# Interleaving the layer-1 norm with the MLA input projections by K quarters, moving the query projection to other PSUM banks, and splitting the first weight tiles piecewise

A Trainium2 kernel in Tile, reviewed for correctness before it was run.

## The reference

~~~python
import jax, jax.numpy as jnp
from jax import lax
import numpy as np
D_MODEL = 2048
BATCH = 1
SEQ = 256
DEPTH = 2
N_EVEN = (DEPTH + 1) // 2
N_ODD = DEPTH // 2
EPS = 1e-6
D_FF = 4 * D_MODEL
GROUP_DIM = 128
D_A = D_MODEL // 2
D_B = D_MODEL - D_A
N_A_GROUPS = D_A // GROUP_DIM
CHUNK = 128
CONV_WIDTH = 31
D_AB_IN = 2 * D_A + 2 * D_B
N_HEADS = 16
Q_RANK = 512
KV_RANK = 512
NOPE_DIM = 128
ROPE_DIM = 64
V_DIM = 128
QK_DIM = NOPE_DIM + ROPE_DIM
D_MLA_IN = Q_RANK + KV_RANK + ROPE_DIM
ROPE_THETA = 10000.0
Q_BLOCK = 128
ATTN_SCALE = QK_DIM ** -0.5
kernel_name = "hybrid_sgu_conv_mla_adaln_trunk"
def _rms(x, g):
    xf = x.astype(jnp.float32)
    y = xf * lax.rsqrt(jnp.mean(xf * xf, axis=-1, keepdims=True) + EPS)
    return (y * g.astype(jnp.float32)).astype(x.dtype)
def _layernorm(x, g, b):
    xf = x.astype(jnp.float32)
    mu = jnp.mean(xf, axis=-1, keepdims=True)
    var = jnp.mean(jnp.square(xf - mu), axis=-1, keepdims=True)
    y = (xf - mu) * lax.rsqrt(var + EPS)
    return (y * g.astype(jnp.float32) + b.astype(jnp.float32)).astype(x.dtype)
def _modulate(h, shift, scale):
    return h * (1 + scale[:, None, :]) + shift[:, None, :]
def _spatial_gating(u, v, v_norm_g, w_s, b_s):
    bsz, s, _ = u.shape
    shp = (bsz, s // CHUNK, CHUNK, N_A_GROUPS, GROUP_DIM)
    v = _rms(v.reshape(shp), v_norm_g)
    mask = jnp.tril(jnp.ones((CHUNK, CHUNK), dtype=w_s.dtype))
    mixed = jnp.einsum('gts,bnsgd->bntgd', w_s * mask, v) + b_s.T[None, None, :, :, None]
    return (u.reshape(shp) * mixed).reshape(bsz, s, D_A)
def _conformer_conv(a, g, conv_w, conv_b, ln_g, ln_b):
    y = a * jax.nn.sigmoid(g)
    y = lax.conv_general_dilated(y, conv_w[:, None, :], window_strides=(1,),
                                 padding=[(CONV_WIDTH - 1, 0)],
                                 dimension_numbers=('NWC', 'WIO', 'NWC'),
                                 feature_group_count=D_B) + conv_b
    return jax.nn.silu(_layernorm(y, ln_g, ln_b))
def _even_mixer(h, w_in, sgu_norm_g, sgu_w, sgu_b, conv_w, conv_b, ln_g, ln_b, w_out):
    proj = h @ w_in
    u, v, a, g = jnp.split(proj, [D_A, 2 * D_A, 2 * D_A + D_B], axis=-1)
    out_a = _spatial_gating(jax.nn.gelu(u), jax.nn.gelu(v), sgu_norm_g, sgu_w, sgu_b)
    out_b = _conformer_conv(a, g, conv_w, conv_b, ln_g, ln_b)
    return jnp.concatenate([out_a, out_b], axis=-1) @ w_out
def _rope_tables(s):
    pos = jnp.arange(s, dtype=jnp.float32)
    inv = ROPE_THETA ** (-jnp.arange(0, ROPE_DIM, 2, dtype=jnp.float32) / ROPE_DIM)
    ang = pos[:, None] * inv[None, :]
    return jnp.cos(ang), jnp.sin(ang)
def _apply_rope(x, cos, sin):
    xf = x.astype(jnp.float32)
    x1, x2 = jnp.split(xf, 2, axis=-1)
    return jnp.concatenate([x1 * cos - x2 * sin, x1 * sin + x2 * cos], axis=-1).astype(x.dtype)
def _segment_head_norm(t, g):
    return jnp.concatenate([_rms(t[..., :NOPE_DIM], g[:NOPE_DIM]),
                            _rms(t[..., NOPE_DIM:], g[NOPE_DIM:])], axis=-1)
def _block_causal_attention(q_nope, q_rope, k_nope, k_rope, v):
    s = q_nope.shape[1]
    outs = []
    for i in range(s // Q_BLOCK):
        q0, q1 = i * Q_BLOCK, (i + 1) * Q_BLOCK
        sc = (jnp.einsum('bqhd,bkhd->bhqk', q_nope[:, q0:q1], k_nope[:, :q1])
              + jnp.einsum('bqhr,bkr->bhqk', q_rope[:, q0:q1], k_rope[:, :q1]))
        sc = sc.astype(jnp.float32) * ATTN_SCALE
        qi = q0 + jnp.arange(Q_BLOCK)
        ki = jnp.arange(q1)
        sc = jnp.where(ki[None, :] <= qi[:, None], sc, -jnp.inf)
        p = jax.nn.softmax(sc, axis=-1).astype(v.dtype)
        outs.append(jnp.einsum('bhqk,bkhd->bqhd', p, v[:, :q1]))
    return jnp.concatenate(outs, axis=1)
def _mla_mixer(h, w_in, q_norm_g, kv_norm_g, w_uq, w_ukv, q_head_g, k_head_g, w_out):
    bsz, s, _ = h.shape
    proj = h @ w_in
    c_q, c_kv, k_rope = jnp.split(proj, [Q_RANK, Q_RANK + KV_RANK], axis=-1)
    q = (_rms(c_q, q_norm_g) @ w_uq).reshape(bsz, s, N_HEADS, QK_DIM)
    kv = (_rms(c_kv, kv_norm_g) @ w_ukv).reshape(bsz, s, N_HEADS, NOPE_DIM + V_DIM)
    k_nope, v = jnp.split(kv, [NOPE_DIM], axis=-1)
    q = _segment_head_norm(q, q_head_g)
    k_nope = _rms(k_nope, k_head_g[:NOPE_DIM])
    k_rope = _rms(k_rope, k_head_g[NOPE_DIM:])
    cos, sin = _rope_tables(s)
    q_rope = _apply_rope(q[..., NOPE_DIM:], cos[:, None, :], sin[:, None, :])
    k_rope = _apply_rope(k_rope, cos, sin)
    o = _block_causal_attention(q[..., :NOPE_DIM], q_rope, k_nope, k_rope, v)
    return o.reshape(bsz, s, N_HEADS * V_DIM) @ w_out
def setup_inputs(seed: int = 0) -> dict:
    key = jax.random.key(seed)
    ks = jax.random.split(key, 32)
    f = jnp.float32
    nrm = lambda k, shp, sc: jax.random.normal(k, shp, f) * sc
    d = D_MODEL
    return {
        "x": nrm(ks[0], (BATCH, SEQ, d), 1.0),
        "c": nrm(ks[1], (BATCH, d), 1.0),
        "norm1_g": 1.0 + nrm(ks[2], (DEPTH, d), 0.02),
        "norm2_g": 1.0 + nrm(ks[3], (DEPTH, d), 0.02),
        "ada_w": nrm(ks[4], (DEPTH, d, 6 * d), 0.5 * d ** -0.5),
        "ada_b": nrm(ks[5], (DEPTH, 6 * d), 0.01),
        "mlp_w1": nrm(ks[6], (DEPTH, d, D_FF), d ** -0.5),
        "mlp_w2": nrm(ks[7], (DEPTH, D_FF, d), D_FF ** -0.5),
        "ab_w_in": nrm(ks[8], (N_EVEN, d, D_AB_IN), d ** -0.5),
        "sgu_norm_g": 1.0 + nrm(ks[9], (N_EVEN, N_A_GROUPS, GROUP_DIM), 0.02),
        "sgu_w": nrm(ks[10], (N_EVEN, N_A_GROUPS, CHUNK, CHUNK), CHUNK ** -0.5),
        "sgu_b": 1.0 + nrm(ks[11], (N_EVEN, N_A_GROUPS, CHUNK), 0.02),
        "conv_w": nrm(ks[12], (N_EVEN, CONV_WIDTH, D_B), CONV_WIDTH ** -0.5),
        "conv_b": nrm(ks[13], (N_EVEN, D_B), 0.01),
        "conv_ln_g": 1.0 + nrm(ks[14], (N_EVEN, D_B), 0.02),
        "conv_ln_b": nrm(ks[15], (N_EVEN, D_B), 0.01),
        "ab_w_out": nrm(ks[16], (N_EVEN, D_A + D_B, d), (D_A + D_B) ** -0.5),
        "mla_w_in": nrm(ks[17], (N_ODD, d, D_MLA_IN), d ** -0.5),
        "mla_q_norm_g": 1.0 + nrm(ks[18], (N_ODD, Q_RANK), 0.02),
        "mla_kv_norm_g": 1.0 + nrm(ks[19], (N_ODD, KV_RANK), 0.02),
        "mla_w_uq": nrm(ks[20], (N_ODD, Q_RANK, N_HEADS * QK_DIM), Q_RANK ** -0.5),
        "mla_w_ukv": nrm(ks[21], (N_ODD, KV_RANK, N_HEADS * (NOPE_DIM + V_DIM)), KV_RANK ** -0.5),
        "mla_q_head_g": 1.0 + nrm(ks[22], (N_ODD, QK_DIM), 0.02),
        "mla_k_head_g": 1.0 + nrm(ks[23], (N_ODD, QK_DIM), 0.02),
        "mla_w_out": nrm(ks[24], (N_ODD, N_HEADS * V_DIM, d), (N_HEADS * V_DIM) ** -0.5),
    }
def reference(x, c, norm1_g, norm2_g, ada_w, ada_b, mlp_w1, mlp_w2,
              ab_w_in, sgu_norm_g, sgu_w, sgu_b, conv_w, conv_b, conv_ln_g, conv_ln_b, ab_w_out,
              mla_w_in, mla_q_norm_g, mla_kv_norm_g, mla_w_uq, mla_w_ukv,
              mla_q_head_g, mla_k_head_g, mla_w_out):
    c_act = jax.nn.silu(c.astype(x.dtype))
    for l in range(DEPTH):
        mod = c_act @ ada_w[l] + ada_b[l]
        shift1, scale1, gate1, shift2, scale2, gate2 = jnp.split(mod, 6, axis=-1)
        h = _modulate(_rms(x, norm1_g[l]), shift1, scale1)
        if l % 2 == 0:
            e = l // 2
            mix = _even_mixer(h, ab_w_in[e], sgu_norm_g[e], sgu_w[e], sgu_b[e], conv_w[e],
                              conv_b[e], conv_ln_g[e], conv_ln_b[e], ab_w_out[e])
        else:
            o = l // 2
            mix = _mla_mixer(h, mla_w_in[o], mla_q_norm_g[o], mla_kv_norm_g[o], mla_w_uq[o],
                             mla_w_ukv[o], mla_q_head_g[o], mla_k_head_g[o], mla_w_out[o])
        x = x + gate1[:, None, :] * mix
        h = _modulate(_rms(x, norm2_g[l]), shift2, scale2)
        x = x + gate2[:, None, :] * (jnp.square(jax.nn.relu(h @ mlp_w1[l])) @ mlp_w2[l])
    return x
_drawn_inputs = setup_inputs
def setup_inputs(seed=0):
    import zlib
    import numpy as np
    out = dict(_drawn_inputs(seed))
    spreads = {}
    factors = {'norm1_g': 8.0,
     'norm2_g': 4.595,
     'sgu_norm_g': 24.179,
     'sgu_b': 8.0,
     'conv_b': 64.0,
     'conv_ln_g': 64.0,
     'conv_ln_b': 64.0,
     'mla_q_norm_g': 30.126,
     'mla_kv_norm_g': 34.966,
     'mla_q_head_g': 31.25,
     'mla_k_head_g': 27.158}
    for name, (base, spread) in spreads.items():
        noise = np.random.default_rng([zlib.crc32(name.encode()), seed]).standard_normal(out[name].shape)
        drawn = base * np.exp(spread * noise) if base else spread * noise
        out[name] = __import__('jax').numpy.asarray(drawn.astype(out[name].dtype))
    for name, factor in factors.items():
        out[name] = (out[name] * factor).astype(out[name].dtype)
    return out
~~~

## The kernel before

This version passed the check below.

Parts that the change does not touch are left out, as marked.

~~~python
from contextlib import ExitStack
import numpy as np
import concourse.bass as bass
import concourse.tile as tile
from concourse import mybir
from concourse.masks import make_identity
F32 = mybir.dt.float32
F32R = mybir.dt.float32r
I32 = mybir.dt.int32
AF = mybir.ActivationFunctionType
ALU = mybir.AluOpType
AX = mybir.AxisListType
P = 128
D = 2048
T = 256
NH = T // P
KB = D // P
DFF = 8192
EPS = 1e-6
DA = 1024
CONV_W = 31
PAD = CONV_W - 1
HEADS = 16
NOPE = 128
ROPE = 64
QK = NOPE + ROPE
VD = 128
QR = 512
KVR = 512
SCALE = QK**-0.5
X_AT, V_AT = 4, 6
AHEAD = 1
R0, R1, R2, R4 = 1.2, 0.8, 0.75, 0.4
RA, NA = 2.5, 4
R3, R5, R6 = 0.3, 6, 0.9
NEG = -(2.0**100)
class Trunk:
    def __init__(self, ctx, tc, t):
        self.tc, self.nc, self.t = tc, tc.nc, t
        pool = lambda n, b, **k: ctx.enter_context(tc.tile_pool(name=n, bufs=b, **k))
        self.const = pool("const", 1)
        self.raw = pool("raw", 4)
        self.wh = pool("wh", 3)
        self.wl = pool("wl", 2)
# ... lines 45 to 49 left out
        self.tr = pool("tr", 2, space=bass.MemoryType.PSUM)
        self.ms = pool("ms", 2, space=bass.MemoryType.PSUM)
        self.ada_queue = []
        self.ada_credit = 0.0
        self.conv_queue = []
        self.hold = False
        self.first = 0
        self.conv_rate = 10
        self.conv_y = {}
        self.quarters = {}
    def rsqrt(self, out, v):
        nc = self.nc
        n = v.shape[-1]
        nc.vector.tensor_scalar(out.bitcast(I32), v.bitcast(I32), -0.5, float(0x5F3759DF), op0=ALU.mult, op1=ALU.add)
        pool, tag = (self.small, "nr") if n <= 16 else (self.tmp, "t512")
        a = pool.tile([P, 2, n], F32, tag=tag, name="nr")
        w, b = a[:, 0, :], a[:, 1, :]
        def square_times(f):
            if n == 1:
                nc.vector.scalar_tensor_tensor(w, out, f, out, op0=ALU.mult, op1=ALU.mult)
            else:
                nc.vector.tensor_tensor(w, out, out, op=ALU.mult)
                nc.vector.tensor_tensor(w, w, f, op=ALU.mult)
        nc.vector.tensor_scalar(b, v, -0.5 * (3 / 8) ** 3, None, op0=ALU.mult)
        square_times(v)
        nc.vector.scalar_tensor_tensor(w, w, -10 / 3, w, op0=ALU.add, op1=ALU.mult)
        nc.vector.scalar_tensor_tensor(out, w, 5.0, out, op0=ALU.add, op1=ALU.mult)
        square_times(b)
        nc.vector.scalar_tensor_tensor(out, w, 1.5 * 3 / 8, out, op0=ALU.add, op1=ALU.mult)
    def split(self, src, hi, lo, engine=None):
        self.nc.scalar.copy(hi, src)
        (engine or self.nc.vector).tensor_tensor(lo, src, hi.bitcast(F32), op=ALU.subtract)
    def act_pair(self, nkb, name):
        hi = self.act.tile([P, nkb, T], F32R, tag="act", name=name + "_h")
        lo = self.act.tile([P, nkb, T], F32R, tag="act", name=name + "_l")
        return hi, lo
    def transpose4(self, srcs):
        ps = self.tr.tile([P, 512], F32, tag="tr", name="trp")
        for i, s in enumerate(srcs):
            w = s.shape[-1]
            self.nc.tensor.transpose(ps[:w, i * P : i * P + s.shape[0]], s, self.ident[: s.shape[0], : s.shape[0]])
        return ps
    def wraw(self, w, k0, nk, n0, nw, whole=False):
        pool, tag = (self.wh, "wh") if whole else (self.raw, "raw")
        raw = pool.tile([P, 4, 512], F32, tag=tag, name="raw")
        if nw > 512:
            raw = raw.rearrange("p a n -> p (a n)")
            self.nc.sync.dma_start(raw[:, :nw], w[k0 * P : (k0 + 1) * P, n0 : n0 + nw])
        else:
            self.nc.sync.dma_start(
                raw[:, :nk, :nw],
                w[k0 * P : (k0 + nk) * P, n0 : n0 + nw].rearrange("(a p) n -> p a n", p=P),
            )
        return raw
    def wtile(self, w, k0, nk, n0, nw):
        raw = self.wraw(w, k0, nk, n0, nw)
        hi = self.wh.tile([P, 4, 512], F32R, tag="wh", name="wh")
        lo = self.wl.tile([P, 4, 512], F32R, tag="wl", name="wl")
        engine = self.nc.gpsimd if self.first else None
        self.split(raw[:, :nk, :nw], hi[:, :nk, :nw], lo[:, :nk, :nw], engine)
        self.first = max(0, self.first - 1)
        self.side_work(nk * nw / 2048)
        return hi, lo
    def side_work(self, size=1.0):
        if self.hold:
            return
        if self.ada_queue:
            self.ada_credit += self.ada_queue[0][0] * size
        while self.ada_queue and self.ada_credit >= 1:
            self.ada_credit -= 1
            self.ada_queue.pop(0)[1]()
        for _ in range(min(self.conv_rate, len(self.conv_queue))):
            self.conv_queue.pop(0)()
    def gemm32(self, ps, x, w, g, n0):
        raw = self.wraw(w, 4 * g, 4, n0, 512, whole=True)
        self.side_work()
        for h in range(NH):
            for k in range(4):
                self.nc.tensor.matmul(
                    ps[h], x[:, 4 * g + k, h * P : (h + 1) * P], raw[:, k, :],
                    start=g + k == 0, stop=4 * g + k == KB - 1,
                )
    def psum2(self):
        return [self.mm.tile([P, 512], F32, tag="mm", name=f"mm{h}") for h in range(NH)]
    def gemm(self, x, xk0, w, k0, nkb, n0, nw, skew=False):
        ps = self.psum2()
        for g in range(0, nkb - 8 if skew else nkb, 4):
            self.gemm_part(ps, x, xk0, w, k0, g, nkb, n0, nw)
        if skew:
            self.gemm_part(ps, x, xk0, w, k0, nkb - 8, nkb, n0, nw, 2)
        return ps
    def gemm_part(self, ps, x, xk0, w, k0, g, nkb, n0, nw, tiles=1, between=None):
        nc = self.nc
        xh, xl = x
        ws = [self.wtile(w, k0 + g + 4 * i, min(4, nkb - g - 4 * i), n0, nw) for i in range(tiles)]
        for h in range(NH):
            o = ps[h][:, :nw]
            for k in range(g, min(g + 4 * tiles, nkb)):
                first, last = k == 0, k == nkb - 1
                hi, lo = ws[(k - g) // 4]
                i = (k - g) % 4
                a = xh[:, xk0 + k, h * P : (h + 1) * P]
                b = xl[:, xk0 + k, h * P : (h + 1) * P]
                nc.tensor.matmul(o, a, hi[:, i, :nw], start=first, stop=False)
                nc.tensor.matmul(o, a, lo[:, i, :nw], start=False, stop=False)
                nc.tensor.matmul(o, b, hi[:, i, :nw], start=False, stop=last)
            if between and h == 0:
                between()
    def gemm_quarter(self, units, x, q, paired):
        ws = []
        for u, (ps, w, n0, nw) in enumerate(units):
            if u == paired:
                self.unit_halves(units[:u], ws, x, q)
            ws.append(self.wtile(w, 4 * q, 4, n0, nw))
            if u >= paired:
                self.unit_halves(units[u : u + 1], ws[u:], x, q)
    def unit_halves(self, units, ws, x, q):
        nc = self.nc
        xh, xl = x
        for h in range(NH):
            for (ps, _, _, nw), (hi, lo) in zip(units, ws):
                o = ps[h][:, :nw]
                for i in range(4):
                    k = 4 * q + i
                    a = xh[:, k, h * P : (h + 1) * P]
                    b = xl[:, k, h * P : (h + 1) * P]
                    nc.tensor.matmul(o, a, hi[:, i, :nw], start=k == 0, stop=False)
                    nc.tensor.matmul(o, a, lo[:, i, :nw], start=False, stop=False)
                    nc.tensor.matmul(o, b, hi[:, i, :nw], start=False, stop=k == KB - 1)
    def ada_finish_col(self, out, layer, j, q, acc):
        nc = self.nc
        ps = self.transpose4([acc[:, i * P : (i + 1) * P] for i in range(4)])
        o = out[:, 4 * q : 4 * q + 4]
        nc.vector.tensor_reduce(o, ps.rearrange("p (a b) -> p a b", a=4), axis=AX.X, op=ALU.add)
        b0 = layer * 96 + j * KB + 4 * q
        nc.vector.tensor_tensor(o, o, self.ada_b[:, b0 : b0 + 4], op=ALU.add)
    def ada_col(self, layer, j):
        nc = self.nc
        box = {}
        def step(kb):
            raw = self.wraw(self.t["ada_w"][layer], kb, 1, j * D, D)
            if kb == 0:
                acc = box["acc"] = self.tmp.tile([P, D], F32, tag="acc", name="acc", bufs=1)
                nc.vector.tensor_scalar(acc, raw, self.cT[:, 0:1], None, op0=ALU.mult)
                return
            acc = box["acc"]
            nc.vector.scalar_tensor_tensor(acc, raw, self.cT[:, kb : kb + 1], acc, op0=ALU.mult, op1=ALU.add)
            if kb == KB - 1:
                out = self.const.tile([P, KB], F32, tag=f"mod{layer}{j}", name=f"mod{layer}{j}")
                for q in range(4):
                    self.ada_finish_col(out, layer, j, q, acc[:, q * 512 : (q + 1) * 512])
                self.mod[layer, j] = out
        return [lambda kb=kb: step(kb) for kb in range(KB)]
    def ada_quarters(self, layer, j0, side=None, aided=0):
        nc = self.nc
        box = {}
        def step(q, g, i):
            if (q, g, i) == (0, 0, 0):
                box["acc"] = self.tmp.tile([P, 2, 2, 512], F32, tag="acc", name="accq", bufs=1)
                for j in (j0, j0 + 1):
                    self.mod[layer, j] = self.const.tile([P, KB], F32, tag=f"mod{layer}{j}", name=f"mod{layer}{j}")
            acc = box["acc"][:, q % 2, i, :]
            raw = self.wraw(self.t["ada_w"][layer], 4 * g, 4, (j0 + i) * D + q * 512, 512)
            for k in range(4):
                c = self.cT[:, 4 * g + k : 4 * g + k + 1]
                if q < aided:
                    prod = acc if g + k == 0 else side[:, D + k * 512 : D + (k + 1) * 512]
                    nc.scalar.activation(prod, raw[:, k, :], AF.Copy, scale=c)
                    if g + k:
                        nc.gpsimd.tensor_tensor(acc, acc, prod, op=ALU.add)
                elif g + k == 0:
                    nc.vector.tensor_scalar(acc, raw[:, k, :], c, None, op0=ALU.mult)
                else:
                    self.last = nc.vector.scalar_tensor_tensor(acc, raw[:, k, :], c, acc, op0=ALU.mult, op1=ALU.add).ins
            if g == 3:
                self.ada_finish_col(self.mod[layer, j0 + i], layer, j0 + i, q, acc)
                if i == 1:
                    self.quarters[layer, j0] = q + 1
        self.quarters[layer, j0] = 0
        return [lambda q=q, g=g, i=i: step(q, g, i) for q in range(4) for g in range(4) for i in range(2)]
    def ada_row(self, layer, j, side=None):
        nc = self.nc
        box = {}
        def step(kb):
            raw = self.wraw(self.t["ada_w"][layer], kb, 1, j * D, D)
            if kb == 0:
                if side is None:
                    acc = self.tmp.tile([P, D], F32, tag="acc", name="acc", bufs=1)
                else:
                    acc = side[:, :D]
                box["acc"] = acc
                nc.gpsimd.memset(acc, 0.0)
                nc.scalar.dma_start(acc[0:1, :], self.t["ada_b"][layer : layer + 1, j * D : (j + 1) * D])
            acc = box["acc"]
            c = self.cT[:, kb : kb + 1]
            if side is None:
                nc.vector.scalar_tensor_tensor(acc, raw, c, acc, op0=ALU.mult, op1=ALU.add)
            else:
                for i in range(2):
                    sl = slice(i * 1024, (i + 1) * 1024)
                    prod = side[:, D + i * 1024 : D + (i + 1) * 1024]
                    nc.scalar.activation(prod, raw[:, sl], AF.Copy, scale=c)
                    nc.gpsimd.tensor_tensor(acc[:, sl], acc[:, sl], prod, op=ALU.add)
        def finish():
            out = self.tmp.tile([P, D], F32, tag="gate", name="gate", bufs=1)
            for q in range(4):
                ps = self.tr.tile([P, 512], F32, tag="tr", name="gps")
                hi, lo = (self.tmp.tile([P, 512], F32R, tag="t512", name="g" + n) for n in "hl")
                self.split(box["acc"][:, q * 512 : (q + 1) * 512], hi, lo)
                nc.tensor.matmul(ps, self.onesr, hi, start=True, stop=False)
                nc.tensor.matmul(ps, self.onesr, lo, start=False, stop=True)
                nc.scalar.copy(out[:, q * 512 : (q + 1) * 512], ps)
            self.mod[layer, j] = out
        return [lambda kb=kb: step(kb) for kb in range(KB)] + [finish]
    def at_end(self, last):
        self.hold = last
        return last
    def ada_more(self, rate, *lists):
        for l in lists:
# ... lines 269 to 275 left out
    def sum_squares(self, h, c):
        nc = self.nc
        junk = self.tmp.tile([P, 512], F32, tag="t512", name="junk")
        nc.scalar.activation(junk, self.x[h][:, c * 512 : (c + 1) * 512], AF.Square, accum_out=self.ssq[h][:, c : c + 1])
    def x_rstd(self, h):
        nc = self.nc
        v = self.small.tile([P, 1], F32, tag="v", name="v")
        nc.vector.tensor_reduce(v, self.ssq[h], axis=AX.X, op=ALU.add)
        nc.vector.tensor_scalar(v, v, 1.0 / D, EPS, op0=ALU.mult, op1=ALU.add)
        r = self.small.tile([P, 1], F32, tag="r", name="r")
        self.rsqrt(r, v)
        return r
    def norm_t(self, h, q, r):
        xn = self.tmp.tile([P, 512], F32, tag="t512", name="xn")
        self.nc.vector.tensor_scalar(xn, self.x[h][:, q * 512 : (q + 1) * 512], r, None, op0=ALU.mult)
        return self.transpose4([xn[:, i * P : (i + 1) * P] for i in range(4)])
    def norm_start(self, layer, which):
        A = self.const.tile([P, KB], F32, tag=f"A{layer}{which}", name="A")
        S = self.mod[layer, 3 * which]
        sc = self.mod[layer, 3 * which + 1]
        g = self.normg[which][:, layer * KB : (layer + 1) * KB]
        r = [self.x_rstd(h) for h in range(NH)]
        def quarter(q):
            qs = slice(4 * q, 4 * q + 4)
            self.nc.vector.scalar_tensor_tensor(A[:, qs], sc[:, qs], 1.0, g[:, qs], op0=ALU.add, op1=ALU.mult)
            for h in range(NH):
                yield h, self.norm_t(h, q, r[h]), [(S[:, k : k + 1], A[:, k : k + 1]) for k in range(4 * q, 4 * q + 4)]
        return quarter
    def norm_quarter(self, quarter, q, pair):
        nc = self.nc
        hi, lo = pair
        for h, ps, cols in quarter(q):
            full = self.tmp.tile([P, 4, P], F32, tag="t512", name="full")
            for i, (b, a) in enumerate(cols):
                nc.scalar.activation(full[:, i, :], ps[:, i * P : (i + 1) * P], AF.Identity, bias=b, scale=a)
            sl = (slice(None), slice(4 * q, 4 * q + 4), slice(h * P, (h + 1) * P))
            nc.vector.tensor_copy(hi[sl], full)
            nc.vector.tensor_tensor(lo[sl], full, hi[sl].bitcast(F32), op=ALU.subtract)
    def norm_mod(self, layer, which):
        pair = self.act_pair(KB, f"h{layer}{which}")
        quarter = self.norm_start(layer, which)
        for q in range(4):
            self.norm_quarter(quarter, q, pair)
        return pair
    def gated(self, src, gate, h, c):
        nc = self.nc
        t = self.tmp.tile([P, 512], F32, tag="t512", name="rt")
        xs = self.x[h][:, c * 512 : (c + 1) * 512]
        nc.vector.tensor_tensor(t, src, gate[:, c * 512 : (c + 1) * 512], op=ALU.mult)
        nc.vector.tensor_tensor(xs, xs, t, op=ALU.add)
    def residual(self, ps, gate, c, last, part=None):
        nc = self.nc
        for h in range(NH):
            t = self.tmp.tile([P, 512], F32, tag="t512", name="rt")
            xs = self.x[h][:, c * 512 : (c + 1) * 512]
            src = ps[h]
            if part is not None:
                nc.vector.tensor_tensor(t, src, part(h), op=ALU.add)
                src = t
            nc.vector.tensor_tensor(t, src, gate[:, c * 512 : (c + 1) * 512], op=ALU.mult)
            nc.vector.tensor_tensor(xs, xs, t, op=ALU.add)
            if last == "norm":
# ... lines 338 to 340 left out
    def mlp(self, layer, last):
        nc = self.nc
        w1, w2 = self.t["mlp_w1"][layer], self.t["mlp_w2"][layer]
        FB = 2048
        x = self.act_pair(KB, f"h{layer}1")
        self.ada_until(lambda: all((layer, j) in self.mod for j in (3, 4)))
        quarter = self.norm_start(layer, 1)
        self.first = 2 if layer == 1 else 0
        self.hold = self.hold and layer > 0
        started = [self.psum2(), self.psum2(), [self.ms.tile([P, 512], F32, tag="ms", name=f"ms{h}") for h in range(NH)]]
        for q in range(4 + AHEAD):
            if q < 4:
                self.ada_until(lambda: self.quarters.get((layer, 3), 4) > q)
                self.norm_quarter(quarter, q, x)
            if q >= AHEAD:
                units = [(ps, w1, u * 512, 512) for u, ps in enumerate(started)]
                self.gemm_quarter(units, x, q - AHEAD, 2 if q == AHEAD else 0)
                self.hold = False
        y0 = self.ext.tile([P, D], F32, tag="e9", name="y0")
        y1 = [self.ext.tile([P, D // 2], F32, tag=f"e4{i}", name=f"y1{i}") for i in "ab"]
        def y(h, c):
            o, c = (y0, c) if h == 0 else (y1[c // 2], c % 2)
            return o[:, c * 512 : (c + 1) * 512]
        for fb in range(DFF // FB):
            hh, hl = self.act_pair(FB // P, f"f{layer}{fb}")
            for u in range(FB // 512):
                ps = started.pop(0) if started else self.gemm(x, 0, w1, 0, KB, fb * FB + u * 512, 512)
                for h in range(NH):
                    r = self.tmp.tile([P, 512], F32, tag="t512", name="relu")
                    nc.scalar.activation(r, ps[h], AF.Relu)
                    s = self.tmp.tile([P, 512], F32, tag="t512", name="sq")
                    nc.vector.tensor_tensor(s, ps[h], r, op=ALU.mult)
                    pt = self.transpose4([s[:, i * P : (i + 1) * P] for i in range(4)]).rearrange("p (a b) -> p a b", a=4)
                    sl = (slice(None), slice(4 * u, 4 * u + 4), slice(h * P, (h + 1) * P))
                    self.split(pt, hh[sl], hl[sl])
            for c in range(4):
                last_block = fb == DFF // FB - 1
                if last_block and c == 3:
                    for h in range(NH):
                        self.gated(y(h, c), self.mod[layer, 5], h, c)
                ps = self.gemm((hh, hl), 0, w2, fb * (FB // P), FB // P, c * 512, 512, self.at_end(c == 3 and fb == DFF // FB - 1))
                if fb == DFF // FB - 1:
                    self.residual(ps, self.mod[layer, 5], c, last, (lambda h: y(h, c)) if c < 3 else None)
                    continue
                for h in range(NH):
                    if fb == 0:
                        nc.scalar.copy(y(h, c), ps[h])
                    else:
                        nc.vector.tensor_tensor(y(h, c), ps[h], y(h, c), op=ALU.add)
    def even(self, layer):
# ... lines 391 to 393 left out
        x = self.act.tile([P, KB, T], F32, tag="act", name="x0")
        side = self.act.tile([P, 2 * D], F32, tag="act", name="side")
# ... lines 396 to 402 left out
        with self.tc.issue_after(self.last):
            quarter = self.norm_start(layer, 0)
        ypad = self.ext.tile([P, 8, PAD + T], F32, tag="e9", name="ypad")
        nc.gpsimd.memset(ypad[:, :, :PAD], 0.0)
        cvsq = self.act.tile([P, 2, 8, T], F32, tag="act", name="cvsq")
        cv, sq = cvsq[:, 0], cvsq[:, 1]
        pa, pg = self.psum2(), self.psum2()
        pa1 = [self.ms.tile([P, 512], F32, tag="ms", name=f"pa1{h}") for h in range(NH)]
        for q in range(4):
            self.ada_until(lambda: self.quarters[layer, 0] > q)
            for h, ps, cols in quarter(q):
                for i, (b, a) in enumerate(cols):
                    nc.scalar.activation(
# ... lines 416 to 423 left out
        for i in range(16):
            mixed += [g1[i]] + ([q34.pop(0)] if i % 2 else [])
        mixed.append(g1[16])
        self.ada_more(R0, mixed)
        self.ada_more(RA, q34[:NA])
        self.ada_more(R1, q34[NA:])
        def taken(pa):
            out = []
            for h in range(NH):
                a = self.tmp.tile([P, 512], F32, tag="t512", name="a")
# ... lines 434 to 436 left out
        def glu(j, pa, pg):
            for h in range(NH):
                a = pa[h]
                s = self.tmp.tile([P, 512], F32, tag="t512", name="sg")
# ... lines 441 to 444 left out
            def tap(b, k):
                if k == 0:
                    self.conv_y[b] = self.ms.tile([P, PAD + T], F32, tag="ms", name="yp")
# ... lines 448 to 463 left out
        vu = self.act.tile([P, 2, NH, 8, P], F32, tag="act", name="vu")
        va, ua = [vu[:, 0, h] for h in range(NH)], [vu[:, 1, h] for h in range(NH)]
        ssv = self.small.tile([P, NH, 8], F32, tag="ssv", name="ssv")
        for j in range(2):
# ... lines 468 to 470 left out
            for h in range(NH):
                vs = va[h][:, 4 * j : 4 * j + 4, :]
                nc.scalar.activation(vs, pv[h].rearrange("p (a b) -> p a b", a=4), AF.Gelu_apprx_tanh)
                q = self.tmp.tile([P, 4, P], F32, tag="t512", name="vq")
                nc.scalar.activation(q, vs, AF.Square)
                nc.vector.tensor_reduce(ssv[:, h, 4 * j : 4 * j + 4], q, axis=AX.X, op=ALU.add)
        rv = self.small.tile([P, NH, 8], F32, tag="rv", name="rv")
# ... lines 478 to 492 left out
        self.ada_until(lambda: (layer, 2) in self.mod and self.quarters[layer, 3] >= 1)
        hh, hl = self.act_pair(KB, "cat")
        for h in range(NH):
            for j in range(2):
                pm = self.tr.tile([P, 512], F32, tag="tr", name="pm")
# ... lines 498 to 505 left out
                pt = self.transpose4([ua[h][:, 4 * j + i, :] for i in range(4)]).rearrange("p (a b) -> p a b", a=4)
                sl = (slice(None), slice(4 * j, 4 * j + 4), slice(h * P, (h + 1) * P))
                self.split(pt, hh[sl], hl[sl])
        wo = t["ab_w_out"][e]
        def layer_norm():
            stat = self.tr.tile([P, 512], F32, tag="tr", name="stat")
            for b in range(8):
                nc.tensor.matmul(stat[:, :T], self.ones, cv[:, b, :], start=b == 0, stop=b == 7)
            mu = self.tmp.tile([P, T], F32, tag="mu", name="mu", bufs=2)
            nc.vector.tensor_scalar(mu, stat[:, :T], 1.0 / DA, None, op0=ALU.mult)
            halves = [slice(0, 4), slice(4, 8)]
            for s in halves:
                nc.vector.tensor_tensor(cv[:, s], cv[:, s], mu.unsqueeze(1).broadcast_to([P, 4, T]), op=ALU.subtract)
                nc.scalar.activation(sq[:, s], cv[:, s], AF.Square)
            stat2 = self.tr.tile([P, 512], F32, tag="tr", name="stat2")
            for b in range(8):
                nc.tensor.matmul(stat2[:, :T], self.ones, sq[:, b, :], start=b == 0, stop=b == 7)
            var = self.tmp.tile([P, T], F32, tag="mu", name="var", bufs=2)
            nc.vector.tensor_scalar(var, stat2[:, :T], 1.0 / DA, EPS, op0=ALU.mult, op1=ALU.add)
            rs = self.tmp.tile([P, T], F32, tag="rs", name="rs", bufs=1)
            self.rsqrt(rs, var)
            for s in halves:
                nc.vector.tensor_tensor(cv[:, s], cv[:, s], rs.unsqueeze(1).broadcast_to([P, 4, T]), op=ALU.mult)
                for b in range(s.start, s.stop):
                    nc.scalar.activation(
                        cv[:, b, :], cv[:, b, :], AF.Silu, bias=self.vecs[:, 80 + b : 81 + b], scale=self.vecs[:, 72 + b : 73 + b]
                    )
                self.split(cv[:, s], hh[:, 8 + s.start : 8 + s.stop], hl[:, 8 + s.start : 8 + s.stop])
        pss = [self.psum2(), self.psum2(), [self.ms.tile([P, 512], F32, tag="ms", name=f"ms{h}") for h in range(NH)]]
        cat = (hh, hl)
        for c, ps in enumerate(pss):
# ... lines 537 to 540 left out
            for g in (0, 4):
                self.gemm_part(ps, cat, 0, wo, 0, g, KB, c * 512, 512)
        for c in range(4):
            if c < 3:
                for g in (8, 12):
                    self.gemm_part(pss[c], cat, 0, wo, 0, g, KB, c * 512, 512)
            else:
                pss.append(self.gemm(cat, 0, wo, 0, KB, c * 512, 512))
            self.residual(pss[c], self.mod[layer, 2], c, "norm")
    def rms_columns(self, srcs):
        nc = self.nc
        n = len(srcs)
        ss = self.small.tile([P, n], F32, tag="rss", name="rss")
        for i, s in enumerate(srcs):
            w = s.shape[-1]
            junk = self.tmp.tile([P, w], F32, tag="t512", name="rj")
# ... lines 557 to 564 left out
        r = self.small.tile([P, n], F32, tag="rr", name="rr")
        self.rsqrt(r, ss)
        return r
    def low_rank(self, src, r, gcol, pair, k0, h):
        nc = self.nc
        xn = self.tmp.tile([P, 512], F32, tag="t512", name="lxn")
        nc.vector.tensor_scalar(xn, src, r, None, op0=ALU.mult)
        ps = self.transpose4([xn[:, i * P : (i + 1) * P] for i in range(4)])
        full = self.tmp.tile([P, 4, P], F32, tag="t512", name="lfull")
        for i in range(4):
            nc.scalar.activation(full[:, i, :], ps[:, i * P : (i + 1) * P], AF.Copy, scale=self.vecs[:, gcol + i : gcol + i + 1])
        sl = (slice(None), slice(k0, k0 + 4), slice(h * P, (h + 1) * P))
        nc.vector.tensor_copy(pair[0][sl], full)
        nc.vector.tensor_tensor(pair[1][sl], full, pair[0][sl].bitcast(F32), op=ALU.subtract)
    def rope(self, out, src, tab, n):
        nc = self.nc
        bc = lambda a, w: a.unsqueeze(1).broadcast_to([P, n, w])
        u = self.tmp.tile([P, n, ROPE], F32, tag="t512", name="ropeu")
        nc.vector.tensor_tensor(u[:, :, :32], src[:, :, 32:], bc(tab[:, 64:96], 32), op=ALU.mult)
        nc.vector.tensor_tensor(u[:, :, 32:], src[:, :, :32], bc(tab[:, 96:128], 32), op=ALU.mult)
        nc.vector.tensor_tensor(out, src, bc(tab[:, :64], 64), op=ALU.mult)
        nc.vector.tensor_tensor(out, out, u, op=ALU.add)
    def odd(self, layer):
        nc, t = self.nc, self.t
        o = layer // 2
        ckvt = self.ext.tile([P, NH * 576 + 768], F32, tag="e9", name="ckv")
        ckv = [ckvt[:, h * 576 : (h + 1) * 576] for h in range(NH)]
        self.setup_odd(ckvt[:, NH * 576 :])
        x = self.norm_mod(layer, 0)
        self.first = 2
        self.hold = False
        win, wuq, wukv, wout = t["mla_w_in"][o], t["mla_w_uq"][o], t["mla_w_ukv"][o], t["mla_w_out"][o]
        cTt = self.act.tile([P, 2, 8, T], F32R, tag="act", name="cT")
        cT = (cTt[:, 0], cTt[:, 1])
        krT = self.ext.tile([P, T], F32, tag="e4b", name="krT")
        p1 = self.gemm(x, 0, win, 0, KB, QR, 320)
        for h in range(NH):
            nc.scalar.copy(ckv[h][:, :320], p1[h][:, :320])
        p2 = self.gemm(x, 0, win, 0, KB, QR + 320, 256)
        for h in range(NH):
            nc.scalar.copy(ckv[h][:, 320:], p2[h][:, :256])
        r = self.rms_columns([ckv[h][:, :KVR] for h in range(NH)] + [ckv[h][:, KVR:] for h in range(NH)])
        for h in range(NH):
            self.low_rank(ckv[h][:, :KVR], r[:, h : h + 1], 100, cT, 4, h)
        pq = self.gemm(x, 0, win, 0, KB, 0, QR)
        rq = self.rms_columns(pq)
        for h in range(NH):
            self.low_rank(pq[h], rq[:, h : h + 1], 96, cT, 0, h)
        for h in range(NH):
            krn = self.tmp.tile([P, 1, ROPE], F32, tag="t512", name="krn")
            nc.vector.tensor_scalar(krn[:, 0, :], ckv[h][:, KVR:], r[:, 2 + h : 3 + h], None, op0=ALU.mult)
            kd = self.tmp.tile([P, 2, ROPE], F32, tag="t512", name="krd")
            self.rope(kd[:, 0:1, :], krn, self.ktab[h], 1)
            nc.vector.tensor_copy(kd[:, 1, :], kd[:, 0, :])
            ps = self.transpose4([kd.rearrange("p a b -> p (a b)")])
            nc.scalar.copy(krT[:, h * P : (h + 1) * P], ps[:, :P])
        oh, ol = self.act_pair(HEADS, "o")
        ring = self.act.tile([P, 4096], F32, tag="act", name="ring")
        kTs = [ring[:, i * 512 : (i + 1) * 512].rearrange("p (a t) -> p a t", a=2) for i in range(2)]
        Vs = [ring[:, 1024 + i * 512 : 1536 + i * 512].rearrange("p (a h d) -> p a h d", a=2, h=NH) for i in range(3)]
        qs = ring[:, 2560:3328].rearrange("p (h a e) -> p h a e", h=NH, a=2)
        ks = ring[:, 3328:3840].rearrange("p (h a e) -> p h a e", h=NH, a=2)
        qro = ring[:, 3840:].rearrange("p (h a e) -> p h a e", h=NH, a=2)
        qbuf = self.ext.tile([P, 2, 3 * T], F32, tag="e9", name="qbuf")
        stats = {}
        def squares(c, s, src):
            if s == 0:
                stats[c] = self.small.tile([P, 3, NH, 2], F32, tag="hss", name="hss")
            for h in range(NH):
                for i in range(2):
                    junk = self.tmp.tile([P, src.shape[-1]], F32, tag="t512", name="hj")
                    nc.scalar.activation(junk, src[:, h, i], AF.Square, accum_out=stats[c][:, s, h, i : i + 1])
        def keys_values(c, ps):
            for h in range(NH):
# ... lines 639 to 647 left out
        def normalized(c):
            f = "p s h a -> p (s h a)"
            ss = stats.pop(c)
            for sl, w in ((slice(0, 2), NOPE), (slice(2, 3), ROPE)):
                nc.vector.tensor_scalar(ss[:, sl], ss[:, sl], 1.0 / w, EPS, op0=ALU.mult, op1=ALU.add)
            r = self.small.tile([P, 3, NH, 2], F32, tag="hr", name="hr")
# ... lines 654 to 658 left out
            u = self.tmp.tile([P, NH, 2, ROPE], F32, tag="t512", name="qru")
# ... lines 660 to 670 left out
        def scores(c):
# ... lines 672 to 674 left out
            for i in range(2):
                rows = slice(i * ROPE, (i + 1) * ROPE)
                sc = self.ms.tile([P, 512], F32, tag="ms", name="sc")
                nc.tensor.matmul(sc[:, : T + P], self.identr, self.mask, start=True, stop=False)
                for qb, off, nk in ((1, 0, T), (0, T, P)):
                    qsl = slice(qb * P, (qb + 1) * P)
                    nc.tensor.matmul(sc[:, off : off + nk], qn[:, i, qsl], kTs[c % 2][:, i, :nk], start=False, stop=False)
                    nc.tensor.matmul(sc[:, off : off + nk], qr[rows, qsl], krT[rows, :nk], start=False, stop=qb == 0)
                m = self.small.tile([P, 2], F32, tag="m", name="m")
                nc.vector.tensor_reduce(m[:, 0:1], sc[:, :T], axis=AX.X, op=ALU.max, negate=True)
                nc.vector.tensor_reduce(m[:, 1:2], sc[:, T : T + P], axis=AX.X, op=ALU.max, negate=True)
                s = self.tmp.tile([P, 384], F32, tag="t512", name="s")
                z = self.small.tile([P, 2], F32, tag="z", name="z")
                nc.scalar.activation(s[:, :T], sc[:, :T], AF.Exp, bias=m[:, 0:1], accum_out=z[:, 0:1])
                nc.scalar.activation(s[:, T:], sc[:, T : T + P], AF.Exp, bias=m[:, 1:2], accum_out=z[:, 1:2])
                nc.vector.reciprocal(z, z)
                nc.vector.tensor_scalar(s[:, :T], s[:, :T], z[:, 0:1], None, op0=ALU.mult)
                nc.vector.tensor_scalar(s[:, T:], s[:, T:], z[:, 1:2], None, op0=ALU.mult)
                out.append(s)
            return out
        def weights_t(ss):
            out = []
            for s in ss:
                pt = self.transpose4([s[:, T:], s[:, :P], s[:, P:T]])
                pT = self.tmp.tile([P, 384], F32, tag="t512", name="pT")
                nc.scalar.copy(pT, pt[:, :384])
                out.append(pT)
            return out
        def attend(c, pTs):
            V = Vs[c % 3]
            po = self.ms.tile([P, 2, T], F32, tag="ms", name="po")
            for i, pT in enumerate(pTs):
                nc.tensor.matmul(po[:, i, :P], V[:, i, 0, :], pT[:, :P], start=True, stop=True)
                nc.tensor.matmul(po[:, i, P:], V[:, i, 0, :], pT[:, P : 2 * P], start=True, stop=False)
                nc.tensor.matmul(po[:, i, P:], V[:, i, 1, :], pT[:, 2 * P :], start=False, stop=True)
            sl = (slice(None), slice(2 * c, 2 * c + 2))
            self.split(po, oh[sl], ol[sl])
        n = HEADS // 2
        ss, pTs = {}, {}
# ... lines 714 to 736 left out
    def setup(self):
        nc, t = self.nc, self.t
        c = self.const
        self.ident = c.tile([P, P], F32, name="ident")
        make_identity(nc, self.ident)
        crow = self.tmp.tile([16, 2, P], F32, tag="t512", name="crow")
# ... lines 743 to 745 left out
        self.cT = c.tile([P, KB], F32, name="cT")
        nc.vector.tensor_copy(self.cT, ps[:, :KB])
        one = self.tmp.tile([P, P], F32, tag="t512", name="one")
        nc.vector.memset(one, 1.0)
        self.onesr = c.tile([P, P], F32R, name="onesr")
        nc.scalar.copy(self.onesr, one)
        self.ones = self.onesr.bitcast(F32)
        vr = self.tmp.tile([P, 3, P], F32, tag="t512", name="vr")
# ... lines 754 to 771 left out
    def setup_x(self):
        nc, t, c = self.nc, self.t, self.const
        self.x = [c.tile([P, D], F32, name=f"x{h}") for h in range(NH)]
        self.ssq = [c.tile([P, 4], F32, name=f"ssq{h}") for h in range(NH)]
# ... lines 776 to 780 left out
    def setup_vectors(self):
        nc, c, vr = self.nc, self.const, self.vr
        ps = self.transpose4([vr[:106, 0], vr[:96, 1], vr[:96, 2]])
        self.vecs = c.tile([P, 112], F32, name="vecs")
        nc.vector.tensor_copy(self.vecs[:, :106], ps[:, :106])
        self.ada_b = c.tile([P, 192], F32, name="ada_b")
        nc.vector.tensor_copy(self.ada_b.rearrange("p (a b) -> p a b", a=2), ps[:, P : 3 * P].rearrange("p (a b) -> p a b", a=2)[:, :, :96])
        self.normg = [self.vecs[:, 0:32], self.vecs[:, 32:64]]
        self.gqk = c.tile([P, 1], F32, name="gqk")
# ... lines 790 to 792 left out
    def setup_even(self):
        nc, t, c = self.nc, self.t, self.const
        self.convw = c.tile([P, 8, CONV_W], F32, name="convw")
        cw = t["conv_w"][0].rearrange("w (b p) -> w b p", p=P)
        for j in range(4):
            r = self.tmp.tile([62, P], F32, tag="t512", name="cwr")
# ... lines 799 to 804 left out
        self.sgug = self.ext.tile([P, 8 * P], F32, tag="e4a", name="sgug")
        nc.gpsimd.dma_start(self.sgug, t["sgu_norm_g"][0].rearrange("g d -> (g d)").partition_broadcast(P))
        self.wsT = self.ext.tile([P, 8, P], F32, tag="e4b", name="wsT")
        for j in range(2):
            ws = self.tmp.tile([P, 4, P], F32, tag="t512", name="ws")
# ... lines 810 to 815 left out
    def setup_odd(self, room):
# ... lines 817 to 822 left out
        self.mask = self.const.tile([P, T + P], F32R, name="mask")
        nc.scalar.copy(self.mask, room[:, : T + P])
        self.identr = self.const.tile([P, P], F32R, name="identr")
# ... lines 826 to 828 left out
        tabs = self.ext.tile([P, 2, NH, 128], F32, tag="e4a", name="tabs")
# ... lines 830 to 853 left out
_INS = [
# ... lines 855 to 863 left out
def kernel(**inputs):
# ... lines 865 to 868 left out
    for name in _INS + ["rope_tab"]:
# ... lines 870 to 873 left out
        t[name] = nc.dram_tensor(f"in_{name}", a.shape, F32, kind="ExternalInput").ap()
    t["out"] = nc.dram_tensor("out", (T, D), F32, kind="ExternalOutput").ap()
# ... lines 876 to 880 left out
~~~

## The change

The odd layer no longer waits for the whole normalised activation before its first projection. It normalises one quarter of K at a time and runs the two KV projections on the preceding quarter with `gemm_quarter`, as `mlp` already does. The query projection accumulates in the `ms` banks, so it need not wait for `p1` and `p2` to be evacuated. The first two weight tiles are split one K block at a time on ScalarE and VectorE, replacing the GpSimd subtract, so the first matmuls can start sooner.

~~~diff
--- before.py
+++ after.py
@@ -75,11 +75,11 @@
         nc.vector.scalar_tensor_tensor(w, w, -10 / 3, w, op0=ALU.add, op1=ALU.mult)
         nc.vector.scalar_tensor_tensor(out, w, 5.0, out, op0=ALU.add, op1=ALU.mult)
         square_times(b)
         nc.vector.scalar_tensor_tensor(out, w, 1.5 * 3 / 8, out, op0=ALU.add, op1=ALU.mult)
-    def split(self, src, hi, lo, engine=None):
+    def split(self, src, hi, lo):
         self.nc.scalar.copy(hi, src)
-        (engine or self.nc.vector).tensor_tensor(lo, src, hi.bitcast(F32), op=ALU.subtract)
+        self.nc.vector.tensor_tensor(lo, src, hi.bitcast(F32), op=ALU.subtract)
     def act_pair(self, nkb, name):
         hi = self.act.tile([P, nkb, T], F32R, tag="act", name=name + "_h")
         lo = self.act.tile([P, nkb, T], F32R, tag="act", name=name + "_l")
         return hi, lo
@@ -104,10 +104,11 @@
     def wtile(self, w, k0, nk, n0, nw):
         raw = self.wraw(w, k0, nk, n0, nw)
         hi = self.wh.tile([P, 4, 512], F32R, tag="wh", name="wh")
         lo = self.wl.tile([P, 4, 512], F32R, tag="wl", name="wl")
-        engine = self.nc.gpsimd if self.first else None
-        self.split(raw[:, :nk, :nw], hi[:, :nk, :nw], lo[:, :nk, :nw], engine)
+        pieces = range(nk) if self.first else (slice(0, nk),)
+        for i in pieces:
+            self.split(raw[:, i, :nw], hi[:, i, :nw], lo[:, i, :nw])
         self.first = max(0, self.first - 1)
         self.side_work(nk * nw / 2048)
         return hi, lo
     def side_work(self, size=1.0):
@@ -310,14 +311,8 @@
                 nc.scalar.activation(full[:, i, :], ps[:, i * P : (i + 1) * P], AF.Identity, bias=b, scale=a)
             sl = (slice(None), slice(4 * q, 4 * q + 4), slice(h * P, (h + 1) * P))
             nc.vector.tensor_copy(hi[sl], full)
             nc.vector.tensor_tensor(lo[sl], full, hi[sl].bitcast(F32), op=ALU.subtract)
-    def norm_mod(self, layer, which):
-        pair = self.act_pair(KB, f"h{layer}{which}")
-        quarter = self.norm_start(layer, which)
-        for q in range(4):
-            self.norm_quarter(quarter, q, pair)
-        return pair
     def gated(self, src, gate, h, c):
         nc = self.nc
         t = self.tmp.tile([P, 512], F32, tag="t512", name="rt")
         xs = self.x[h][:, c * 512 : (c + 1) * 512]
@@ -589,25 +584,32 @@
         o = layer // 2
         ckvt = self.ext.tile([P, NH * 576 + 768], F32, tag="e9", name="ckv")
         ckv = [ckvt[:, h * 576 : (h + 1) * 576] for h in range(NH)]
         self.setup_odd(ckvt[:, NH * 576 :])
-        x = self.norm_mod(layer, 0)
+        x = self.act_pair(KB, f"h{layer}0")
+        quarter = self.norm_start(layer, 0)
         self.first = 2
-        self.hold = False
         win, wuq, wukv, wout = t["mla_w_in"][o], t["mla_w_uq"][o], t["mla_w_ukv"][o], t["mla_w_out"][o]
         cTt = self.act.tile([P, 2, 8, T], F32R, tag="act", name="cT")
         cT = (cTt[:, 0], cTt[:, 1])
         krT = self.ext.tile([P, T], F32, tag="e4b", name="krT")
-        p1 = self.gemm(x, 0, win, 0, KB, QR, 320)
+        p1, p2 = self.psum2(), self.psum2()
+        for q in range(4 + AHEAD):
+            if q < 4:
+                self.norm_quarter(quarter, q, x)
+            if q >= AHEAD:
+                units = [(p1, win, QR, 320), (p2, win, QR + 320, 256)]
+                self.gemm_quarter(units, x, q - AHEAD, 2 if q == AHEAD else 0)
+                self.hold = False
         for h in range(NH):
             nc.scalar.copy(ckv[h][:, :320], p1[h][:, :320])
-        p2 = self.gemm(x, 0, win, 0, KB, QR + 320, 256)
-        for h in range(NH):
             nc.scalar.copy(ckv[h][:, 320:], p2[h][:, :256])
         r = self.rms_columns([ckv[h][:, :KVR] for h in range(NH)] + [ckv[h][:, KVR:] for h in range(NH)])
         for h in range(NH):
             self.low_rank(ckv[h][:, :KVR], r[:, h : h + 1], 100, cT, 4, h)
-        pq = self.gemm(x, 0, win, 0, KB, 0, QR)
+        pq = [self.ms.tile([P, 512], F32, tag="ms", name=f"pq{h}") for h in range(NH)]
+        for g in range(0, KB, 4):
+            self.gemm_part(pq, x, 0, win, 0, g, KB, 0, QR)
         rq = self.rms_columns(pq)
         for h in range(NH):
             self.low_rank(pq[h], rq[:, h : h + 1], 96, cT, 0, h)
         for h in range(NH):
~~~

## The check

The check is the build for the chip, then a run in the instruction-level simulator with its race detector on. The run must end, and the outputs must be finite and agree with the reference within bounds. The ways it can end:

A. it passes
B. a data race: two accesses to the same memory (SBUF, PSUM or DRAM) that nothing orders, a PSUM bank conflict among them
C. a semaphore race: a wait that different increments can meet, or an increment or clear that is not ordered with a wait and can change what the wait sees
D. deadlock or hang: instructions wait on each other for ever, whether the build finds the cycle, the simulator stops, or the run times out
E. NaN or inf turns up in an output or on the way
F. wrong values: finite, but they differ from the reference by more than the check allows
G. a read of memory that was never written or still holds another tile's data, or an access out of bounds
H. the build refuses the kernel: no space, an operand or instruction that the hardware rules do not allow, or a check of the builder such as low-precision accumulation
I. the chip stops the program with an error

## The review, before the run

**Least trusted place: the `gemm_quarter` call in `odd`.** The helper is unchanged and was written for three units:

- `if u == paired: self.unit_halves(units[:u], ws, x, q)` issues the deferred units.
- `if u >= paired:` issues each later unit at once.

In `mlp`, `started` has three entries and `paired` is 2 at `q == AHEAD`. At `u == 2` the first two units run, and then the third.

In `odd`, `units = [(p1, win, QR, 320), (p2, win, QR + 320, 256)]` has two entries, and the call again passes `2 if q == AHEAD else 0`. Tracing `q == 1`, which is K quarter 0:

- `u = 0`: 0 is not 2. `wtile` is appended, and 0 >= 2 is false.
- `u = 1`: 1 is not 2. `wtile` is appended, and 1 >= 2 is false.
- The loop ends with no call to `unit_halves`.

Weight rows 0..511 are therefore loaded and split, but no matmul uses them. For `q = 2, 3, 4`, `paired` is 0. The `u == 0` call gets an empty list, and both units run with k = 4..15.

There are two consequences:

1. Blocks k = 0..3, a quarter of the contraction, are missing from `p1` and `p2`.
2. `start=k == 0` is never true for these four tiles. Their first matmul accumulates without clearing the written bits. The four `mm` banks were last filled by MLP matmuls over 512 columns, so the bits are set. The Trainium skill's PSUM page says such a matmul adds to the old data and raises no error. Finite layer-0 MLP results are summed into c_kv and k_rope.

**Size of the error.** With roughly equal blocks, dropping 4 of 16 removes about a quarter of the energy. That is about half of the RMS value, before the stale sum is counted. `rms_columns` rescales the rows but cannot restore their direction. Keys, values and the rope key all derive from these columns, so attention and everything after it change. The stale data is finite, the norms are regularised and the softmax subtracts its maximum, so NaN is unlikely.

**Which symptom comes first.** If the simulator treats the accumulating output as a read, it refuses bytes of an earlier tile. If the output counts as a write only, the run ends with wrong numbers. Later reads of `p1[h][:, :320]` and `p2[h][:, :256]` see bytes the new tile has written, so they would not be refused.

**Checked and found safe:**

- **PSUM capacity:** `p1` and `p2` need four `mm` tiles, the count `even` and `mlp` already hold open with two `psum2()` calls. `pq` takes the two `ms` tiles, which `sc` reuses only after `rms_columns(pq)` and `low_rank`. Transposes stay in `tr`.
- **`pq` accumulation:** `gemm_part` with g = 0, 4, 8, 12 covers k = 0..15, with `start` at 0 and `stop` at 15.
- **Piecewise split:** `raw[:, i, :nw]` for i in 0..3 covers the same elements as the slice, and both GEMMs pass nk = 4. Only the engine of the subtract changes.
- **Slots:** the unused quarter-0 `wh` and `wl` tiles are released after their own accessors, so they block nothing. `cTt` is still first written after the `x` pair.
- **Side work:** `hold` stays true for two more `wtile` calls. That loses 0.625 + 0.5 of size, which only delays the ada queue slightly.
- **Norm:** `norm_quarter` runs for q = 0..3, each before its consuming quarter. `norm_mod` has no other visible caller.
- **Ordering:** Tile supplies all the waits, and no manual semaphore is touched.

Chances: A 2, B 1, C 0, D 2, E 4, F 55, G 32, H 3, I 1.

Forecast: F.

## The result

The version read memory that it had not written, or went out of bounds.

~~~text
RuntimeError: Attempt to read data for psum tensor mm0_7224 (id: 203) accessed memory that's potentially conflicting with
  - mm0_6902 (line 134, 
~~~

## The repair

A later version passed the same check. Against the failing version:

~~~diff
--- before.py
+++ after.py
@@ -158,18 +158,20 @@
                 between()
     def gemm_quarter(self, units, x, q, paired):
         ws = []
         for u, (ps, w, n0, nw) in enumerate(units):
             if u == paired:
                 self.unit_halves(units[:u], ws, x, q)
             ws.append(self.wtile(w, 4 * q, 4, n0, nw))
             if u >= paired:
                 self.unit_halves(units[u : u + 1], ws[u:], x, q)
+        if paired == len(units):
+            self.unit_halves(units, ws, x, q)
     def unit_halves(self, units, ws, x, q):
         nc = self.nc
         xh, xl = x
         for h in range(NH):
             for (ps, _, _, nw), (hi, lo) in zip(units, ws):
                 o = ps[h][:, :nw]
                 for i in range(4):
                     k = 4 * q + i
                     a = xh[:, k, h * P : (h + 1) * P]
~~~

## Why

**The fault.** `gemm_quarter` issues matmuls at only two places, and the new call in `odd` reaches neither of them for the first K quarter.

- `if u == paired: self.unit_halves(units[:u], ws, x, q)` runs the deferred units when the loop arrives at unit number `paired`.
- `if u >= paired:` runs each later unit on its own.

`odd` passes two units, `[(p1, win, QR, 320), (p2, win, QR + 320, 256)]`, with `2 if q == AHEAD else 0`. With `AHEAD` 1, the trip `q == 1` has `paired` 2 while `u` takes only 0 and 1. Both weight tiles are loaded and split, and no matmul is issued. `mlp` passes three units, so there `u == 2` exists.

**The order of events.**

1. Trip `q == 1` should have multiplied k = 0..3 into `p1` and `p2`. It does nothing to them.
2. Trip `q == 2` calls with `paired` 0 and K quarter 1, so k runs over 4..7. The first matmul into `p1[0]` is the one with k = 4.
3. Its flag is `start=k == 0`, which is false. The tile has never been written, so this matmul takes over a PSUM slot that an earlier tile used and adds to what is there.
4. Adding reads the destination. Those bytes still belong to the earlier tile, and the run stops.

The message fits. It reports a read "for psum tensor mm0_7224" that meets `mm0_6902 (line 134, `. Counted through the printed file, with one line added by the change in `wtile`, line 134 is `return [self.mm.tile([P, 512], F32, tag="mm", name=f"mm{h}") for h in range(NH)]` in `psum2`. So the older tile also came from `psum2`, and both are the h = 0 tile of a pair.

**The repair.** Only two lines are added, after the loop in `gemm_quarter`:

`if paired == len(units):`
`self.unit_halves(units, ws, x, q)`

At `q == 1` in `odd`, `paired` and `len(units)` are both 2, so both units now run on k = 0..3. The k = 0 matmul carries `start=True` and comes first in code for each of the four tiles. The other calls are unaffected: `mlp` compares 2 with 3 or 0 with 3, and the later trips in `odd` compare 0 with 2.

This cures the fault. Setting `start` at k = 4 would have removed the refused read but left a quarter of the contraction out of c_kv and k_rope. The added call restores both, and the repaired version passed the whole check, values included. A `paired` greater than the number of units would still drop work, though no printed call does that.

**What is not involved.** The piecewise split in `wtile`, the move of `pq` to the `ms` banks, the removal of `norm_mod` and the merged copies into `ckv` all stand unchanged in the version that passed.

**What stays open.** The message is cut off and does not name the reading instruction. It does not say whether `mm0_7224` is `p1[0]` or `p2[0]`. That the reader is the k = 4 accumulating matmul follows from the code. The evacuating copies read only columns that matmuls had written. What the values would have been without the stop was not run.

## On a chip

Yes. By the Trainium skill's PSUM page, a matmul without `first_mm` adds where earlier matmuls left the written bits set and raises no error. By the code, `p1` and `p2` would then hold stale sums from earlier `mm` tiles and lack k = 0..3, giving wrong keys, values and rope key; this was not run on a chip.

## The review in hindsight

The review named the cause: it traced `u = 0` and `u = 1` against `paired` 2, found that no `unit_halves` call is reached, and saw that `start=k == 0` is never true for the four tiles. It then chose F, and the result is G.

The step that went wrong is the one left open: "If the simulator treats the accumulating output as a read, it refuses bytes of an earlier tile. If the output counts as a write only, the run ends with wrong numbers." The greater weight went to the second branch without a reason. The review had just written that this matmul "adds to the old data", and an add needs the old value, so the access is a read. The slot's last owner was another `psum2` tile, so the bytes belonged to a tile already replaced.

Order settles the letter as well. Values are compared only after the run ends, so a refused read in the middle of the run comes first.

## What to carry to other kernels

When a helper that defers work until a loop index reaches a threshold gets a new caller, run its loop by hand with that caller's list length; a threshold equal to the length may never be reached. For each PSUM tile, find the first matmul issued in code order and check that its `start` is true, not only that some k in the range would make it so. A first matmul with `start=False` into a tile that nothing else has written adds to what an earlier tile left wherever the written bits are still set, so expect a memory-ownership check to stop the run there before any comparison of values.
